# A change to a kernel

A Trainium2 kernel in raw Bass. Each change is traced through the code before it is run; then its result is given, and at the end why.

## The inputs

From the reference program:

~~~python
D_MODEL = 1024
BATCH = 1
SEQ = 256
DEPTH = 1
A_HEADS = 4
A_HEAD_DIM = 128
A_WIDTH = A_HEADS * A_HEAD_DIM
A_CHUNK = 128
B_WIDTH = 512
B_KERNEL = 31
C_HEADS = 8
C_NOPE = 64
C_ROPE = 32
C_QK_DIM = C_NOPE + C_ROPE
C_VDIM = 64
C_Q_RANK = 384
C_KV_RANK = 256
Q_BLOCK = 128
ROPE_THETA = 10000.0
N_BRANCHES = 3
N_EXPERTS = 16
EXPERT_FF = 1536
CAPACITY_FACTOR = 2
EPS = 1e-6
IN_SIZES = (
    A_WIDTH,
    A_WIDTH,
    A_WIDTH,
    A_WIDTH,
    4 * A_HEADS,
    2 * B_WIDTH,
    C_Q_RANK,
    C_KV_RANK,
    C_ROPE,
    N_BRANCHES * D_MODEL,
)
IN_WIDTH = int(sum(IN_SIZES))
IN_OFFSETS = tuple(int(o) for o in np.cumsum(IN_SIZES)[:-1])
DEPTH_2 = 2
N_A = DEPTH_2 // 2
N_B = DEPTH_2 - N_A
CHUNK = 128
D_GATE = D_MODEL
N_GROUPS = 8
GROUP_DIM = D_GATE // N_GROUPS
N_HEADS = 8
HEAD_DIM = 64
V_DIM = 2 * HEAD_DIM
QK_WIDTH = N_HEADS * 2 * HEAD_DIM
V_WIDTH = N_HEADS * V_DIM
D_FF = int(math.ceil(8 * D_MODEL / 3 / 256) * 256)
_drawn_inputs = setup_inputs
def setup_inputs(seed=0):
    out = dict(first_inputs(seed))
    for name, value in second_inputs(seed + 1).items():
        if name != "x":
            out[name + "_2"] = value
    return out
def setup_inputs(seed=0):
    import zlib
    import numpy as np
    out = dict(_drawn_inputs(seed))
    spreads = {}
    factors = {'a_norm_g': 25.452,
     'conv_ln_g': 19.686,
     'conv_ln_b': 19.896,
     'cq_norm_g': 8.0,
     'ckv_norm_g': 8.0,
     'q_norm_g': 8.0,
     'k_norm_g': 5.775,
     'a_v_norm_2': 66.96,
     'b_norm_2': 11.618,
     'b_lambda_2': 6.084,
     'b_subln_2': 95.764,
     'conv_b': 3.9,
     'ffn_norm_g': 8.0,
     'a_b_sp_2': 23.208,
     'ffn_norm_2': 3.753,
     'a_norm_2': 6.074,
     'kv_norm_2': 2.894}
    for name, (base, spread) in spreads.items():
        noise = np.random.default_rng([zlib.crc32(name.encode()), seed]).standard_normal(out[name].shape)
        drawn = base * np.exp(spread * noise) if base else spread * noise
        out[name] = __import__('jax').numpy.asarray(drawn.astype(out[name].dtype))
    for name, factor in factors.items():
        out[name] = (out[name] * factor).astype(out[name].dtype)
    return out
~~~

## The kernel

This version passes the check below. Parts that the changes do not touch are left out, as marked.

~~~python
from contextlib import ExitStack
import concourse.bass as bass
from concourse import mybir
F32 = mybir.dt.float32
F32R = mybir.dt.float32r
ALU = mybir.AluOpType
ACT = mybir.ActivationFunctionType
AX = mybir.AxisListType
P = 128
SEQ = 256
T = SEQ // P
D = 1024
DC = D // P
EPS = 1e-6
BANK = 512
# ... lines 16 to 34 left out
D_FF = 2816
# ... lines 36 to 39 left out
COLS = {}
# ... lines 41 to 51 left out
CONSTS = {}
# ... lines 53 to 60 left out
class Stream:
    def __init__(self, ctx, nc, name, ring, bufs):
# ... lines 63 to 68 left out
        self.used = ctx.enter_context(nc.semaphore(f"{name}_used"))
# ... lines 70 to 75 left out
    def add(self, pieces, by_dve=False):
# ... lines 77 to 80 left out
        if by_dve:
# ... lines 82 to 95 left out
    def split_hi(self, act, g):
        if g >= len(self.pieces):
            return
        n = self.size(g)
        act.wait_ge(self.landed[g % self.slots], self.arrive[g])
        if g >= self.bufs:
            act.wait_ge(self.used, g - self.bufs + 1)
        act.activation(self.hi[:, g % self.bufs, 0:n], self.ring[:, g % self.slots, 0:n],
                       ACT.Copy).then_inc(self.hi_ready, 1)
    def split_lo(self, eng, g):
        if g >= len(self.pieces):
            return
        n = self.size(g)
        eng.wait_ge(self.hi_ready, g + 1)
        eng.tensor_tensor(self.lo[:, g % self.bufs, 0:n], self.ring[:, g % self.slots, 0:n],
                          self.hi[:, g % self.bufs, 0:n].bitcast(F32),
                          ALU.subtract).then_inc(self.lows[g][0], 1)
# ... lines 113 to 119 left out
def dense_granule(pe, st, g, outs, hi, lo, k0, n, first, last, turned=None, part=None):
# ... lines 121 to 125 left out
    for k in range(begin, end):
        if turned is not None:
            pe.wait_ge(turned[0], turned[1][k0 + k])
        for t in range(T):
            mm = three_products(pe, outs[t], hi[:, k0 + k, t * P:(t + 1) * P], lo[:, k0 + k, t * P:(t + 1) * P],
                                whi[:, k, :], wlo[:, k, :], first and k == 0, last and k == nk - 1)
    if end == nk:
        mm.then_inc(st.used, 1)
# ... lines 134 to 161 left out
def chunks(w, k0, nk, n0, n):
    return w[k0 * P:(k0 + nk) * P, n0:n0 + n].rearrange("(k p) n -> p k n", p=P)
# ... lines 164 to 172 left out
def mixer(nc, m, I):
    with ExitStack() as ctx:
        def sb(name, shape, dt=F32):
            return ctx.enter_context(nc.sbuf_tensor("sb_" + name, shape, dt))
        def sem(name):
            return ctx.enter_context(nc.semaphore(name))
        ring = sb("mix_ring", [P, 3, 2048])
        st = Stream(ctx, nc, "mix", ring[:, :, :], 2)
# ... lines 181 to 183 left out
        def dense(name, w, k_chunks, per, n0, n, by_dve=False):
            blocks[name] = [(st.add([(0, per, n, chunks(w, k, per, n0, n))], by_dve), k, per, n)
                            for k in range(0, k_chunks, per)]
        w_in = I["w_in"][0]
        dense("cq", w_in, DC, 4, Z_CQ, C_QR, True)
        dense("ckv", w_in, DC, 4, Z_CKV, C_KVR + C_ROPE, True)
        dense("g", w_in, DC, 8, Z_G, 4 * A_HEADS, True)
        dense("ug", w_in, DC, 4, Z_UG, B_W, True)
        dense("ua", w_in, DC, 4, Z_UA, B_W, True)
        for j in range(2):
            dense(f"uq{j}", I["w_uq"][0], C_QR // P, 3, j * 384, 384)
        for j in range(2):
            dense(f"ukv{j}", I["w_ukv"][0], C_KVR // P, 2, j * 512, 512)
        for name, n0 in (("q", Z_Q), ("k", Z_K), ("v", Z_V), ("o", Z_O)):
            dense(name, w_in, DC, 4, n0, A_W)
        for j in range(6):
            dense(f"gt{j}", w_in, DC, 4, Z_GTS + j * 512, 512)
        for br, w in (("a", I["w_a_out"][0]), ("b", I["w_b_out"][0]), ("c", I["w_c_out"][0])):
            for h in range(2):
                dense(f"y{br}{h}", w, 4, 4, h * 512, 512)
        for h in range(2):
            dense(f"out{h}", I["w_out"][0], DC, 4, h * 512, 512)
        order = list(blocks)
# ... lines 207 to 349 left out
        parity = {name: i % 2 for i, name in enumerate(order)}
# ... lines 351 to 354 left out
        by_dve = {"g"} | {f"y{b}{h}" for b in "abc" for h in range(2)} | {"out0", "out1"}
        evac_at, na, nd = {}, 0, 0
        for name in order:
            if name in by_dve:
# ... lines 359 to 387 left out
        def _(act):
            first = P + 8
            act.dma_start(m.consts[:, 0:first], I["c_consts"][:, 0:first]).then_inc(const_in, 16)
            act.dma_start(m.cols[:, :], I["v_cols"]).then_inc(const_in, 16)
            act.dma_start(m.consts[:, first:], I["c_consts"][:, first:]).then_inc(rows_in, 16)
# ... lines 393 to 395 left out
            st.split_hi(act, 0)
            act.wait_ge(const_in, 32)
            norm_hi_act(act, m, 0, NB4, xhi, col(m, "mix"), xhi_ready, 0)
            for g in range(1, lookahead):
                st.split_hi(act, g)
# ... lines 401 to 403 left out
            for what, v in steps:
                if what == "split":
                    st.split_hi(act, v)
                elif what == "evac" and v not in by_dve and v != "ua":
                    b = zbanks(v)
                    n = blocks[v][0][3]
                    act.wait_ge(st.used, last_gran(v) + 1)
# ... lines 411 to 422 left out
                    else:
# ... lines 424 to 437 left out
                        else:
                            j = int(v[2])
                            act.wait_ge(hss_ready, 1)
                            dsts = [gt[:, t, j // 2, (j % 2) * BANK:(j % 2 + 1) * BANK] for t in range(T)]
# ... lines 442 to 499 left out
                elif what == "b4":
# ... lines 501 to 506 left out
                    act.wait_ge(st.used, last_gran("gt5") + 1)
# ... lines 508 to 516 left out
        def _(pe):
# ... lines 518 to 520 left out
            for what, v in steps:
                if what == "gran":
# ... lines 523 to 525 left out
                    if i == 0 and part != (2, 4):
                        at = order.index(name)
                        if at >= 2:
                            pe.wait_ge(*evac_at[order[at - 2]])
# ... lines 530 to 677 left out
        def _(dve):
# ... lines 679 to 685 left out
            st.split_lo(dve, 0)
            dve.wait_ge(const_in, 32)
            norm_lo_dve(dve, m, 0, NB4, xhi, xlo, col(m, "mix"), xhi_ready, xlo_ready, 0)
            for g in range(1, lookahead):
                st.split_lo(dve, g)
            dve.wait_ge(m.rstd_ready, 1)
            dve.wait_ge(rows_in, 48)
            for what, v in steps:
                if what == "split":
                    if st.lows[v][0] is st.lo_dve:
                        st.split_lo(dve, v)
# ... lines 697 to 706 left out
                elif what == "evac" and (v in by_dve or v == "ua"):
                    b = zbanks(v)
                    dve.wait_ge(st.used, last_gran(v) + 1)
# ... lines 710 to 719 left out
                    elif v[0] == "y":
# ... lines 721 to 723 left out
                        for t in range(T):
                            dst = merged[:, t, h * BANK:(h + 1) * BANK] if br == 0 else ytmp[:, t, :]
                            ins = dve.scalar_tensor_tensor(dst, gt[:, t, br, h * BANK:(h + 1) * BANK], 1.0, ps[:, b[t], :],
# ... lines 727 to 729 left out
                        if br > 0:
                            for t in range(T):
                                dst = merged[:, t, h * BANK:(h + 1) * BANK]
# ... lines 733 to 738 left out
                    else:
                        h = int(v[3])
                        for t in range(T):
                            ins = dve.tensor_tensor(m.x[:, t, h * BANK:(h + 1) * BANK], ps[:, b[t], :],
                                                    m.x[:, t, h * BANK:(h + 1) * BANK], ALU.add)
# ... lines 744 to 777 left out
                elif what == "conv":
                    w0, _ = COLS["conv_w"]
                    for c in range(4):
                        if v == 0:
                            dve.wait_ge(upad_ready, c + 1)
                            ins = dve.tensor_scalar(conv[:, c, :], upad[:, c, 0:SEQ], m.cols[:, w0 + c:w0 + c + 1],
                                                    col(m, "conv_b")[:, c:c + 1], ALU.mult, ALU.add)
                        else:
                            dve.wait_ge(conv_step, 4 * (v - 1) + c + 1)
                            w = w0 + v * 4 + c
# ... lines 788 to 919 left out
        def _(pool):
# ... lines 921 to 930 left out
            for what, v in steps:
                if what == "split":
                    if st.lows[v][0] is st.lo_pool:
                        st.split_lo(pool, v)
# ... lines 935 to 970 left out
def experts(nc, m, I, st):
    with ExitStack() as ctx:
        def sb(name, shape, dt=F32):
            return ctx.enter_context(nc.sbuf_tensor("sb_" + name, shape, dt))
        def sem(name):
            return ctx.enter_context(nc.semaphore(name))
# ... lines 977 to 996 left out
        at = CONSTS["causal"][0]
        xgs = m.consts[:, at:at + DC * CAP].rearrange("p (k c) -> p k c", k=DC)
        hotgs = sb("hotgs", [P, T, J, CAP])
        at = CONSTS["anti"][0]
        gs = m.consts[:, at:at + SEQ]
# ... lines 1002 to 1012 left out
        used, xgs_ready, g_ps, gs_ready, sg_ready, h_ready, hT_ps, hT_ready, y_act, y_dve, scattered = (
# ... lines 1014 to 1019 left out
        def _(sp):
# ... lines 1021 to 1025 left out
            with sp.Fori(1, N_EXP) as e:
                for i in range(NS):
                    sp.wait_ge(used, e * NS + (i + 1 - NS))
                    load_expert(sp, m, I, e, i)
            sp.wait_ge(used, (N_EXP - 1) * NS + EARLY)
# ... lines 1031 to 1033 left out
        def _(act):
# ... lines 1035 to 1049 left out
            with act.Fori(0, N_EXP) as e:
# ... lines 1051 to 1054 left out
                act.wait_ge(used, e * NS + 4)
                act.activation(sg[:, :], ps[:, GATE, 0:FJ], ACT.Silu).then_inc(sg_ready, 1)
                act.wait_ge(used, e * NS + 10)
                act.activation(ysb[:, 0:BANK], ps[:, DOWN[0], :], ACT.Copy).then_inc(y_act, 1)
            act.wait_ge(scattered, N_EXP)
            for h in range(2):
                act.activation(m.x[:, 0, h * BANK:(h + 1) * BANK], ps[:, ACC[h], :], ACT.Copy)
        @block.tensor
        def _(pe):
# ... lines 1064 to 1071 left out
            for t in range(T):
                for h in range(2):
                    pe.matmul(ps[:, ACC[2 * t + h], :], m.ident, m.x[:, t, h * BANK:(h + 1) * BANK], start=True, stop=True)
# ... lines 1075 to 1095 left out
            with pe.Fori(0, N_EXP) as e:
# ... lines 1097 to 1101 left out
                for i in range(8):
# ... lines 1103 to 1108 left out
                    mm.then_inc(used, 1)
# ... lines 1110 to 1114 left out
                for i in range(4):
# ... lines 1116 to 1121 left out
                    mm.then_inc(used, 1)
                pe.wait_ge(y_act, e + 1)
                pe.wait_ge(y_dve, e + 1)
                for t in range(T):
                    for h in range(2):
                        mm = pe.matmul(ps[:, ACC[2 * t + h], :], gs[:, t * P:(t + 1) * P], ysb[:, h * BANK:(h + 1) * BANK],
# ... lines 1128 to 1130 left out
        def _(dve):
# ... lines 1132 to 1178 left out
            with dve.Fori(0, N_EXP) as e:
                dve.wait_ge(sg_ready, e + 1)
                dve.wait_ge(used, e * NS + 8)
# ... lines 1182 to 1184 left out
                dve.wait_ge(used, e * NS + 12)
                dve.tensor_copy(ysb[:, BANK:], ps[:, DOWN[1], :]).then_inc(y_dve, 1)
            dve.wait_ge(scattered, N_EXP)
            for h in range(2):
                dve.tensor_copy(m.x[:, 1, h * BANK:(h + 1) * BANK], ps[:, ACC[2 + h], :])
        @block.gpsimd
        def _(pool):
            norm_pool(pool, m, 1)
            def take(e):
                pool.tensor_copy(xgs[:, :, :], xgT[:, :, bass.ds(e * CAP, CAP)]).then_inc(xgs_ready, 1)
                pool.tensor_copy(hotgs[:, :, :, :],
                                 hotg[:, :, bass.ds(e, 1), :].to_broadcast([P, T, J, CAP])).then_inc(xgs_ready, 1)
            pool.wait_ge(hotg_ready, T)
            pool.wait_ge(xg_act, DC // 2)
            pool.wait_ge(xg_dve, DC // 2)
            take(0)
            with pool.Fori(0, N_EXP - 1) as e:
                pool.wait_ge(used, e * NS + 8)
                take(e + 1)
FW = 256
FN = D_FF // FW
FC = FW // P
def second_stream(m, ctx, nc, I):
    st = Stream(ctx, nc, "net", m.ring[:, :].rearrange("p (s n) -> p s n", n=2048), 3)
    at = {}
    def dense(name, w, n0, by_dve=()):
        at[name] = [st.add([(0, 4, BANK, chunks(w, k, 4, n0, BANK))], k in by_dve) for k in (0, 4)]
    def ffn(l):
        gu, down = I["ffn_w_gu_2"][l], I["ffn_w_down_2"][l]
        at[f"ffn{l}"] = len(st.pieces)
        def gate_up(b):
            for k in (0, 4):
                st.add([(0, 4, FW, chunks(gu, k, 4, b * FW, FW)), (4 * FW, 4, FW, chunks(gu, k, 4, D_FF + b * FW, FW))],
                       by_dve=l == 1 and b == 0)
        for b in range(FN):
            gate_up(b)
            if b >= 1:
# ... lines 1222 to 1234 stand in the diff
            at[f"o{h}"].append(st.add([(0, 4, BANK, chunks(I["b_w_o_2"][0], k, 4, h * BANK, BANK))], by_dve=True))
    ffn(1)
    return st, at
def add_to_x(dve, m, st, at, name, banks, h, done=None):
    dve.wait_ge(st.used, at[name][-1] + 1)
    for t in range(T):
        dst = m.x[:, t, h * BANK:(h + 1) * BANK]
        ins = dve.tensor_tensor(dst, m.ps[:, banks[t], :], dst, ALU.add)
    if done is not None:
        ins.then_inc(done, 1)
def gmlp(nc, m, I, st, at, use):
    with ExitStack() as ctx:
        def sb(name, shape, dt=F32):
            return ctx.enter_context(nc.sbuf_tensor("sb_" + name, shape, dt))
        def sem(name):
            return ctx.enter_context(nc.semaphore(name))
        ps = m.ps
        ut, vt = sb("g_u", [P, T, D]), sb("g_v", [P, T, D])
        wsp, gain = sb("wsp", [P, G_GROUPS, P]), sb("g_gain", [P, D])
        bst, bmv, bvar, brs = sb("g_bst", [P, T, 2, 6]), sb("g_bmv", [P, T, 2]), sb("g_bvar", [P, T]), sb("g_brs", [P, T])
        tmp = sb("g_tmp", [P, G_GROUPS, T, P])
        wsp_in, gain_in, wsp_ready = sem("wsp_in"), sem("gain_in"), sem("wsp_ready")
        z_act, var_ready, rs_ready, v_ready, sp_ps, mix_ready, mixT_ps, mhi, mlo, out_read = (
            sem(s) for s in ("g_z_act", "g_var_ready", "g_rs_ready", "g_v_ready", "sp_ps", "g_mix_ready", "g_mixT_ps",
                             "g_mhi", "g_mlo", "g_out_read"))
        dve_step, tmp_ready = sem("g_dve_step"), sem("g_tmp_ready")
        xhi_ready, xlo_ready = sem("g_xhi_ready"), sem("g_xlo_ready")
        order = ["v0", "v1", "u0", "u1"]
        first = at["v0"][0]
        last = at["go1"][-1]
        look = 2
        NB = [4, 5, 6, 7]
        block = ctx.enter_context(nc.Block())
        def zb(i):
            return [2 * (i % 2) + t for t in range(T)]
        @block.sync
        def _(sp):
            sp.dma_start(wsp[:, :, :], I["w_spT"]).then_inc(wsp_in, 16)
            sp.dma_start(gain[:, :], I["a_v_norm_2"][0].partition_broadcast(P)).then_inc(gain_in, 16)
            for g in range(first + st.slots, last + 1 + st.slots):
                st.load(sp, g)
        @block.scalar
        def _(act):
            st.split_hi(act, first)
            norm_hi_act(act, m, use, NB, m.xhi, col(m, "gmlp"), xhi_ready, 0)
            st.split_hi(act, first + 1)
            norm_act(act, m, use)
            for i in range(BANK // P):
                act.activation(m.zero[:, i * P:(i + 1) * P], m.ident, ACT.Copy, scale=0.0)
            for i, name in enumerate(order):
                for g in at[name]:
                    st.split_hi(act, g + look)
                if i == 0:
                    act.wait_ge(m.rstd_ready, use + 1)
                act.wait_ge(st.used, at[name][-1] + 1)
                for t in range(T):
                    dst = (vt, ut)[i // 2][:, t, (i % 2) * BANK:(i % 2 + 1) * BANK]
                    act.activation(dst, ps[:, zb(i)[t], :], ACT.Gelu_apprx_tanh, scale=m.rstd[:, t:t + 1]).then_inc(z_act, 1)
            for half, name in ((0, "go0"), (1, "go1")):
                for c in range(4 * half, 4 * half + 4):
                    act.wait_ge(mixT_ps, c // 2 + 1)
                    act.activation(m.xhi[:, c, :], turned_ps(m, [0, 1, 2, 3], c), ACT.Copy).then_inc(mhi, 1)
                for g in at[name]:
                    st.split_hi(act, g + look)
        @block.gpsimd
        def _(pool):
            pool.wait_ge(wsp_in, 16)
            pool.tensor_tensor(wsp[:, :, :], wsp[:, :, :],
# ... lines 1303 to 1309 stand in the diff
                    pool.tensor_scalar(bvar[:, :], bmv[:, :, 1], EPS, None, ALU.add).then_inc(rs_ready, 1)
                    pool.wait_ge(rs_ready, 1)
                    pool.tensor_tensor(brs[:, :], bvar[:, :], m.half[:, 0:T], ALU.pow).then_inc(rs_ready, 1)
        @block.tensor
        def _(pe):
            turn_tokens(pe, m, m.x, NB)
            for i, name in enumerate(order):
                if i >= 2:
                    pe.wait_ge(z_act, T * (i - 1))
                for j, g in enumerate(at[name]):
                    dense_granule(pe, st, g, [ps[:, b, :] for b in zb(i)], m.xhi, m.xlo, 4 * j, BANK, j == 0, j == 1,
                                  (xlo_ready, range(1, DC + 1)) if i == 0 else None)
                    if name == "u1" and j == 0:
                        pe.wait_ge(v_ready, T)
                        pe.wait_ge(wsp_ready, 1)
                        for q in range(G_GROUPS):
                            mm = pe.matmul(ps[:, 4 + q // 2, (q % 2) * SEQ:(q % 2 + 1) * SEQ], wsp[:, q, :],
                                           vt[:, :, q * P:(q + 1) * P], start=True, stop=True)
                            if q % 2:
                                mm.then_inc(sp_ps, 1)
            def turn(half):
                pe.wait_ge(z_act, (3 + half) * T)
                for b in (2 * half, 2 * half + 1):
                    pe.wait_ge(mix_ready, 2 * b + 2)
                    for cc in range(2):
                        for t in range(T):
                            c = 2 * b + cc
                            mm = pe.transpose(ps[:, b, cc * SEQ + t * P:cc * SEQ + (t + 1) * P], ut[:, t, c * P:(c + 1) * P], m.ident)
                    mm.then_inc(mixT_ps, 1)
            for h in range(2):
                for j, g in enumerate(at[f"go{h}"]):
                    if h == 0:
                        turn(j)
                    dense_granule(pe, st, g, [ps[:, 4 + 2 * h + t, :] for t in range(T)], m.xhi, m.xlo, 4 * j, BANK,
                                  j == 0, j == 1, (mlo, range(1, DC + 1)) if h == 0 else None)
        @block.vector
        def _(dve):
            n_step = [0]
            def link(ins):
                n_step[0] += 1
                ins.then_inc(dve_step, 1)
# ... lines 1351 to 1357 stand in the diff
                    dve.tensor_tensor(m.xlo[:, c, :], turned_ps(m, [0, 1, 2, 3], c), m.xhi[:, c, :].bitcast(F32),
                                      ALU.subtract).then_inc(mlo, 1)
            for i in range(2):
                dve.wait_ge(z_act, T * (i + 1))
                for t in range(T):
                    ins = dve.bn_stats(bst[:, t, i, :], vt[:, t, i * BANK:(i + 1) * BANK])
            link(ins)
            for t in range(T):
                ins = dve.bn_aggr(bmv[:, t, :], bst[:, t, :, :].rearrange("p i s -> p (i s)"))
            ins.then_inc(var_ready, 1)
            dve.wait_ge(rs_ready, 2)
            for t in range(T):
                dve.tensor_scalar(vt[:, t, :], vt[:, t, :], bmv[:, t, 0:1], brs[:, t:t + 1], ALU.subtract,
                                  ALU.mult).then_inc(v_ready, 1)
            dve.wait_ge(gain_in, 16)
            for half in range(2):
                groups = range(4 * half, 4 * half + 4)
                for q in groups:
                    dve.wait_ge(sp_ps, q // 2 + 1)
                    dve.tensor_tensor(tmp[:, q, :, :], ps[:, 4 + q // 2, (q % 2) * SEQ:(q % 2 + 1) * SEQ].rearrange("p (t d) -> p t d", t=T),
                                      gain[:, q * P:(q + 1) * P].unsqueeze(1).to_broadcast([P, T, P]), ALU.mult).then_inc(tmp_ready, 1)
                if half == 1:
                    low_half(0)
                dve.wait_ge(z_act, (3 + half) * T)
                dve.wait_ge(tmp_ready, 4 * half + 4)
                for q in groups:
                    sl = slice(q * P, (q + 1) * P)
                    dve.scalar_tensor_tensor(ut[:, :, sl], tmp[:, q, :, :], col(m, "b_sp")[:, q:q + 1], ut[:, :, sl],
                                             ALU.add, ALU.mult).then_inc(mix_ready, 1)
            low_half(1)
            for h in range(2):
                add_to_x(dve, m, st, at, f"go{h}", [4 + 2 * h + t for t in range(T)], h)
def swiglu(nc, m, I, st, at, l, use):
    with ExitStack() as ctx:
        def sb(name, shape, dt=F32):
            return ctx.enter_context(nc.sbuf_tensor(f"sb_f{l}_" + name, shape, dt))
        def sem(name):
            return ctx.enter_context(nc.semaphore(f"f{l}_" + name))
# ... lines 1396 to 1398 left out
        xhi_ready, xlo_ready, silu_ready, ft_ready, turn_ps, ahi_ready, alo_ready, sums_ready = (
            sem(s) for s in ("xhi_ready", "xlo_ready", "silu_ready", "ft_ready", "turn_ps", "ahi_ready", "alo_ready", "sums_ready"))
        g0 = at[f"ffn{l}"]
        n_gran = 3 * FN
# ... lines 1403 to 1405 left out
        ROUND, BLOCKS = 6, 2
        TURNS = (FN - 3) // BLOCKS
        look = 2
        def shift(it, n):
            return 0 if isinstance(it, int) and it == 0 else it * n
        def w_hi(act, i, it):
            g = g0 + i
            n = st.size(g)
            act.wait_ge(st.landed[g % st.slots], shift(it, 16 * len(st.pieces[g])) + st.arrive[g])
            act.wait_ge(st.used, shift(it, ROUND) + (g - st.bufs + 1))
# ... lines 1416 to 1418 left out
        def w_lo(eng, i, it):
            g = g0 + i
            n = st.size(g)
            eng.wait_ge(st.hi_ready, shift(it, ROUND) + (g + 1))
            eng.tensor_tensor(st.lo[:, g % st.bufs, 0:n], st.ring[:, g % st.slots, 0:n],
                              st.hi[:, g % st.bufs, 0:n].bitcast(F32), ALU.subtract).then_inc(st.lows[g][0], 1)
        def lo_done(eng, i, it):
            s, n = st.lows[g0 + i]
            eng.wait_ge(s, shift(it, 2 if is_down(i) else 4) + n)
        def gu_index(b):
            return 0 if b == 0 else 2 + 3 * (b - 1)
        def down_index(b):
            return 4 + 3 * b if b < FN - 1 else n_gran - 1
        block = ctx.enter_context(nc.Block())
        @block.sync
        def _(sp):
            def load(i, it):
                g = g0 + i
                lo_done(sp, i - st.slots, it)
# ... lines 1438 to 1440 left out
            def pieces(i, it):
                if is_down(i):
                    b = (i - 2) // 3
                    src = I["ffn_w_down_2"][l, bass.ds(it * (BLOCKS * FW) + b * FW, FW), :].rearrange("(k p) n -> p k n", p=P)
# ... lines 1445 to 1447 left out
                return [(a * 4 * FW, 4, FW, rows[:, bass.ds(it * (BLOCKS * FW) + (a * D_FF + b * FW), FW)]
# ... lines 1449 to 1459 left out
        def _(act):
# ... lines 1461 to 1464 left out
            def part(b, it):
                i = gu_index(b)
                for r in range(3 if b else 2):
                    if i + r + look < n_gran:
                        w_hi(act, i + r + look, it)
                    else:
                        st.split_hi(act, g0 + n_gran)
                    if r == 1:
                        act.wait_ge(st.used, shift(it, ROUND) + (g0 + i + 2))
                        for t in range(T):
                            act.activation(sg[:, t, :], ps[:, GU[t], 0:FW], ACT.Silu, scale=m.rstd[:, t:t + 1]).then_inc(silu_ready, 1)
                act.wait_ge(turn_ps, shift(it, BLOCKS) + (b + 1))
# ... lines 1477 to 1479 left out
            with act.Fori(0, TURNS) as it:
                for b in range(1, 1 + BLOCKS):
                    part(b, it)
            for b in range(FN - 2, FN):
                part(b, 0)
            st.split_hi(act, g0 + n_gran + 1)
        @block.gpsimd
        def _(pool):
            norm_pool(pool, m, use)
            for i in range(look, 2 + look):
                w_lo(pool, i, 0)
            with pool.Fori(0, TURNS) as it:
                for r in range(ROUND):
                    if not is_down(2 + look + r):
                        w_lo(pool, 2 + look + r, it)
            for i in range(2 + look + ROUND * TURNS, n_gran):
                if not is_down(i):
                    w_lo(pool, i, 0)
            for g in range(g0 + n_gran, min(g0 + n_gran + look, len(st.pieces))):
                if st.lows[g][0] is st.lo_pool:
                    st.split_lo(pool, g)
        @block.tensor
        def _(pe):
            turn_tokens(pe, m, m.x, NB)
            def gate_up(b, it):
                for j in range(2):
                    i = gu_index(b) + j
                    lo_done(pe, i, it)
                    whi, wlo = [x[:, (g0 + i) % st.bufs, :].rearrange("p (a k n) -> p k a n", a=2, n=FW) for x in (st.hi, st.lo)]
                    for k in range(4):
                        c = 4 * j + k
                        if b == 0:
                            pe.wait_ge(xlo_ready, c + 1)
                        for t in range(T):
# ... lines 1514 to 1525 stand in the diff
                            at_, al_ = ahi[:, k, t * P:(t + 1) * P], alo[:, k, t * P:(t + 1) * P]
                            out = ps[:, ACC[2 * t + h], :]
                            for a, w in ((at_, whi), (at_, wlo), (al_, whi)):
# ... lines 1529 to 1535 stand in the diff
                    for t in range(T):
                        mm = pe.transpose(ps[:, TURN, c * SEQ + t * P:c * SEQ + (t + 1) * P], ft[:, t, c * P:(c + 1) * P], m.ident)
                mm.then_inc(turn_ps, 1)
            gate_up(0, 0)
            for b in ACC:
                pe.matmul(ps[:, b, :], m.zero[:, 0:P], m.zero[:, :], start=True, stop=True)
            turn(0, 0)
            with pe.Fori(0, TURNS) as it:
                for b in range(1, 1 + BLOCKS):
# ... lines 1545 to 1554 stand in the diff
            norm_lo_dve(dve, m, use, NB, m.xhi, m.xlo, gain, xhi_ready, xlo_ready, 0)
            if l == 1:
                w_lo(dve, 1, 0)
            def part(b, it):
                i = gu_index(b)
                for r in range(3 if b else 2):
                    if i + r + look < n_gran and is_down(i + r + look):
                        w_lo(dve, i + r + look, it)
                for t in range(T):
                    dve.wait_ge(silu_ready, shift(it, T * BLOCKS) + (T * b + t + 1))
                    dve.scalar_tensor_tensor(ft[:, t, :], ps[:, GU[t], FW:], m.rstd[:, t:t + 1], sg[:, t, :], ALU.mult,
                                             ALU.mult).then_inc(ft_ready, 1)
                dve.wait_ge(ahi_ready, shift(it, BLOCKS) + (b + 1))
                dve.tensor_tensor(alo[:, :, :].rearrange("p c s -> p (c s)"), ps[:, TURN, :],
                                  ahi[:, :, :].rearrange("p c s -> p (c s)").bitcast(F32), ALU.subtract).then_inc(alo_ready, 1)
            dve.wait_ge(m.rstd_ready, use + 1)
            part(0, 0)
            with dve.Fori(0, TURNS) as it:
                for b in range(1, 1 + BLOCKS):
                    part(b, it)
            for b in range(FN - 2, FN):
                part(b, 0)
            for g in range(g0 + n_gran, min(g0 + n_gran + look, len(st.pieces))):
                if st.lows[g][0] is st.lo_dve:
                    st.split_lo(dve, g)
            for t in range(T):
                dve.wait_ge(*((sums_ready, 1), (st.used, g0 + n_gran))[t])
                for h in range(2):
                    dst = m.x[:, t, h * BANK:(h + 1) * BANK]
                    dve.tensor_tensor(dst, ps[:, ACC[2 * t + h], :], dst, ALU.add)
def diff_attention(nc, m, I, st, at, use):
    with ExitStack() as ctx:
        def sb(name, shape, dt=F32):
            return ctx.enter_context(nc.sbuf_tensor("sb_" + name, shape, dt))
        def sem(name):
            return ctx.enter_context(nc.semaphore(name))
# ... lines 1591 to 1610 left out
        order = ["q0", "k0", "w0", "q1", "k1", "w1"]
        fill = [[("q1", 0, None), ("q1", 1, None)]]
        fill += [[(name, j, (0, 1)), (name, j, (1, 4))]
                 for name, j in (("k1", 0), ("k1", 1), ("w1", 0), ("w1", 1), ("o0", 0), ("o1", 0))]
        fill += [[None, ("o0", 1, (0, 2))], [None, ("o1", 1, (0, 2))]]
        tail = (("o0", 1, (2, 4)), ("o1", 1, (2, 4)))
        first, last = at["q0"][0], at["o1"][-1]
        look = 2
        NB = [4, 5, 6, 7]
        QK, S, AO = 4, (5, 6), 7
        SCALE = float(D_DIM) ** -0.5
        slopes = [2.0 ** (-8.0 * (h + 1) / D_HEADS) for h in range(D_HEADS)]
        spans = [slice(0, P), slice(P, 3 * P)]
        block = ctx.enter_context(nc.Block())
        def zb(name):
            i = order.index(name) if name in order else int(name[1])
            return [2 * (i % 2) + t for t in range(T)]
        def z_done(name):
            return T * (order.index(name) + 1)
        splits = [[8, 9], [10], [11], [12], [13], [14], [15], [16], []]
        @block.sync
        def _(sp):
            sp.dma_start(dist[:, :], I["c_late"][:, 0:3 * P]).then_inc(dist_in, 16)
            sp.dma_start(lam_in_[:, :], I["v_lam"]).then_inc(lam_in, 16)
            for g in range(first + st.slots, last + 1 + st.slots):
                st.load(sp, g)
        @block.scalar
        def _(act):
            def evac(name):
                act.wait_ge(st.used, at[name][-1] + 1)
                for t in range(T):
                    dst = {"q": qt, "k": kt, "w": vt}[name[0]][:, t, int(name[1]) * BANK:(int(name[1]) + 1) * BANK]
                    act.activation(dst, ps[:, zb(name)[t], :], ACT.Copy, scale=m.rstd[:, t:t + 1]).then_inc(z_act, 1)
            for b in range(4):
                act.wait_ge(m.xturn_ps, 4 * use + b + 1)
                for hi, name in ((m.xhi, "bq"), (khi, "kv")):
# ... lines 1647 to 1659 stand in the diff
                    act.wait_ge(qk_ps, s + 1)
                    if s >= 1:
                        act.wait_ge(s_ps, s)
                    act.activation(qkT[:, :, :].rearrange("p a s -> p (a s)"), ps[:, QK, :], ACT.Copy).then_inc(qkT_ready, 1)
                if s >= 1:
                    act.wait_ge(aT_ps, s)
                    act.activation(eT[:, :], ps[:, S[0], 0:3 * P], ACT.Copy).then_inc(aT_ready, 1)
                    if fill[s - 1][1][0] in order and fill[s - 1][1][1] == 1:
                        evac(fill[s - 1][1][0])
                for g in splits[s] if s >= 1 else splits[0][:1]:
                    st.split_hi(act, first + g)
                if s >= 1:
                    act.wait_ge(o_ps, s)
                    for t in range(T):
                        act.activation(on[:, t, :], ps[:, AO, t * P:(t + 1) * P], ACT.Square,
                                       scale=sm[:, (s - 1) % 2, 4 + t:5 + t], accum_out=ost[:, 0, t:t + 1]).then_inc(osum_ready, 1)
                if s < D_HEADS:
                    act.wait_ge(mx_ready, s + 1)
                    for i in range(2):
                        for t in range(T):
                            act.activation(e[:, i, spans[t]], e[:, i, spans[t]], ACT.Exp, bias=mx[:, 1, 2 * i + t:2 * i + t + 1],
                                           scale=SCALE, accum_out=sm[:, s % 2, 2 * i + t:2 * i + t + 1]).then_inc(e_ready, 1)
                if s >= 1:
                    act.wait_ge(oT_ps, s)
                    act.activation(yhi[:, s - 1, :], ps[:, AO, SEQ:], ACT.Copy, scale=sub[:, 0:1]).then_inc(ohi, 1)
                else:
                    st.split_hi(act, first + splits[0][1])
        @block.gpsimd
        def _(pool):
            n_step = [0]
            def link(ins):
                n_step[0] += 1
                ins.then_inc(pool_step, 1)
                pool.wait_ge(pool_step, n_step[0])
            def bias_of(h):
# ... lines 1695 to 1704 stand in the diff
            for s in range(1, D_HEADS + 1):
                pool.wait_ge(osum_ready, T * s)
                link(pool.tensor_scalar(ost[:, 1, :], ost[:, 0, :], 1.0 / D_V, EPS, ALU.mult, ALU.add))
                pool.tensor_tensor(ost[:, 2, :], ost[:, 1, :], m.half[:, 0:T], ALU.pow).then_inc(ors_ready, 1)
                if s + 1 < D_HEADS:
                    bias_of(s + 1)
        @block.tensor
        def _(pe):
            def granule(name, j, part=None):
                if j == 0 and name[0] == "o":
                    pe.wait_ge(z_act, z_done(("k1", "w1")[int(name[1])]))
                elif j == 0 and order.index(name) >= 2:
                    pe.wait_ge(z_act, z_done(order[order.index(name) - 2]))
                if name[0] == "o":
                    pe.wait_ge(olo, 4 * j + (part[1] if part else 4))
                hi, lo = {"q": (m.xhi, m.xlo), "o": (yhi, ylo)}.get(name[0], (khi, klo))
                turned = {"q0": (xlo_ready, [4 * (c // 2) + c % 2 + 1 for c in range(DC)]),
                          "k0": (xlo_ready, [4 * (c // 2) + c % 2 + 3 for c in range(DC)])}.get(name)
                dense_granule(pe, st, at[name][j], [ps[:, b, :] for b in zb(name)], hi, lo, 4 * j, BANK, j == 0, j == 1, turned, part)
            turn_tokens(pe, m, m.x, NB)
            for name in order[:3]:
                for j in range(2):
                    granule(name, j)
            pe.wait_ge(xlo_ready, 2 * DC)
            for s in range(D_HEADS + 1):
                if s < D_HEADS:
                    pe.wait_ge(z_act, z_done("k1" if s >= 4 else "k0"))
                    if s >= 1:
                        pe.wait_ge(qkT_ready, s)
                    for a, src in ((0, qt), (1, kt)):
                        for t in range(T):
                            mm = pe.transpose(ps[:, QK, a * SEQ + t * P:a * SEQ + (t + 1) * P], src[:, t, s * P:(s + 1) * P], m.ident)
                    mm.then_inc(qk_ps, 1)
                if s >= 1:
# ... lines 1739 to 1754 left out
                if s >= 1:
# ... lines 1756 to 1759 left out
                    pe.wait_ge(z_act, z_done("w1" if h >= 4 else "w0"))
# ... lines 1761 to 1773 left out
        def _(dve):
# ... lines 1775 to 1796 left out
            st.split_lo(dve, first + splits[0][0])
            for s in range(D_HEADS + 1):
# ... lines 1799 to 1826 left out
                for g in splits[s] if s >= 1 else splits[0][1:]:
                    st.split_lo(dve, first + g)
            for h in range(2):
                add_to_x(dve, m, st, at, f"o{h}", zb(f"o{h}"), h)
# ... lines 1831 to 1856 left out
def program(nc, I, out):
    m = Shared()
    with ExitStack() as ctx:
        def sb(name, shape, dt=F32):
            return ctx.enter_context(nc.sbuf_tensor("sb_" + name, shape, dt))
        def sem(name):
            return ctx.enter_context(nc.semaphore(name))
        m.ps = ctx.enter_context(nc.psum_tensor("ps", [P, 8, BANK], F32))
# ... lines 1865 to 1872 left out
        st, at = second_stream(m, ctx, nc, I)
# ... lines 1874 to 1877 left out
        m.zero = sb("zero", [P, BANK], F32R)
        gmlp(nc, m, I, st, at, 2)
        swiglu(nc, m, I, st, at, 0, 3)
        diff_attention(nc, m, I, st, at, 4)
        swiglu(nc, m, I, st, at, 1, 5)
        final_norm(nc, m, I, out, 6)
_INS = ["x", "w_in", "w_a_out", "w_b_out", "w_uq", "w_ukv", "w_c_out", "w_out", "w_router", "w_e_gate", "w_e_up",
        "w_e_down", "a_w_in_2", "a_v_norm_2", "a_w_out_2", "ffn_w_gu_2", "ffn_w_down_2", "kv_w_2",
        "b_w_q_2", "b_w_o_2", "final_norm_2"]
def constants():
# ... lines 1888 to 1893 left out
    turn = lambda y: y.reshape(T, P, 16).transpose(1, 0, 2).reshape(P, T * 16)
    c = {
# ... lines 1896 to 1898 left out
        "cos": turn(np.cos(ang)), "sin": turn(np.sin(ang)),
# ... lines 1900 to 1922 left out
def kernel(**inputs):
# ... lines 1924 to 1928 left out
    I = {n: nc.dram_tensor(n, a.shape, mybir.dt.from_np(a.dtype), kind="ExternalInput").ap() for n, a in arrays.items()}
# ... lines 1930 to 1932 left out
~~~

## The check

Each version is built for the chip and then run in the instruction-level simulator with its race detector on. The run must end, and the outputs must be finite and agree with the reference within bounds. A version can fail by a data race, a semaphore race, a deadlock, NaN or inf, wrong values, a read of memory that it has not written, or a refusal by the build. The simulator fills memory that was never written with NaN and refuses most reads of bytes that still belong to an earlier tile.

## Change 1, to the kernel above

~~~diff
--- before.py
+++ after.py
@@ -1222,13 +1222,13 @@
                 st.add([(0, FC, D, chunks(down, (b - 1) * FC, FC, 0, D))], by_dve=True)
         st.add([(0, FC, D, chunks(down, (FN - 1) * FC, FC, 0, D))], by_dve=True)
     for name, n0 in (("v0", D), ("v1", D + BANK), ("u0", 0), ("u1", BANK)):
-        dense(name, I["a_w_in_2"][0], n0, by_dve=(0, 4) if name == "v0" else ())
+        dense(name, I["a_w_in_2"][0], n0, by_dve=(0, 4) if name[0] == "v" else ())
     for h in range(2):
         dense(f"go{h}", I["a_w_out_2"][0], h * BANK)
     ffn(0)
     for h in range(2):
         for name, w, n0 in (("q", I["b_w_q_2"][0], 0), ("k", I["kv_w_2"], 0), ("w", I["kv_w_2"], D)):
-            dense(f"{name}{h}", w, n0 + h * BANK, by_dve=(4,) if name + str(h) == "q0" else (0, 4) if h == 1 and name != "q" else ())
+            dense(f"{name}{h}", w, n0 + h * BANK, by_dve=(0, 4) if name + str(h) == "q0" or h == 1 and name != "q" else ())
     at["o0"], at["o1"] = [], []
     for k in (0, 4):
         for h in range(2):
@@ -1303,7 +1303,7 @@
                                const(m, "upto").unsqueeze(1).to_broadcast([P, G_GROUPS, P]), ALU.mult).then_inc(wsp_ready, 1)
             norm_pool(pool, m, use)
             for i, name in enumerate(order + ["go0", "go1"]):
-                for g in at[name]:
+                for g in at[name] if i else []:
                     st.split_lo(pool, g + look)
                 if name == "v1":
                     pool.wait_ge(var_ready, 1)
@@ -1351,7 +1351,8 @@
                 dve.wait_ge(dve_step, n_step[0])
             st.split_lo(dve, first)
             norm_lo_dve(dve, m, use, NB, m.xhi, m.xlo, col(m, "gmlp"), xhi_ready, xlo_ready, 0)
-            st.split_lo(dve, first + 1)
+            for i in range(1, 4):
+                st.split_lo(dve, first + i)
             def low_half(half):
                 for c in range(4 * half, 4 * half + 4):
                     dve.wait_ge(mhi, 2 * (c // 2) + 2)
@@ -1514,12 +1515,13 @@
                             mm = three_products(pe, ps[:, GU[t], :], m.xhi[:, c, t * P:(t + 1) * P], m.xlo[:, c, t * P:(t + 1) * P],
                                                 whi[:, k, :, :], wlo[:, k, :, :], c == 0, c == DC - 1)
                     mm.then_inc(st.used, 1)
-            def down(b, it):
+            def down(b, it, tiles=range(T)):
                 i = down_index(b)
-                lo_done(pe, i, it)
-                pe.wait_ge(alo_ready, shift(it, BLOCKS) + (b + 1))
+                if 0 in tiles:
+                    lo_done(pe, i, it)
+                    pe.wait_ge(alo_ready, shift(it, BLOCKS) + (b + 1))
                 whi, wlo = [x[:, (g0 + i) % st.bufs, :].rearrange("p (k n) -> p k n", n=D) for x in (st.hi, st.lo)]
-                for t in range(T):
+                for t in tiles:
                     for k in range(FC):
                         for h in range(2):
                             hs = slice(h * BANK, (h + 1) * BANK)
@@ -1529,7 +1531,8 @@
                                 mm = pe.matmul(out, a, w[:, k, hs], start=False, stop=True, skip_group_check=True)
                     if b == FN - 1 and t == 0:
                         mm.then_inc(sums_ready, 1)
-                mm.then_inc(st.used, 1)
+                if T - 1 in tiles:
+                    mm.then_inc(st.used, 1)
             def turn(b, it):
                 pe.wait_ge(ft_ready, shift(it, T * BLOCKS) + T * (b + 1))
                 for c in range(FC):
@@ -1545,10 +1548,13 @@
                     gate_up(b, it)
                     down(b - 1, it)
                     turn(b, it)
-            for b in range(FN - 2, FN):
-                gate_up(b, 0)
-                down(b - 1, 0)
-                turn(b, 0)
+            gate_up(FN - 2, 0)
+            down(FN - 3, 0)
+            turn(FN - 2, 0)
+            gate_up(FN - 1, 0)
+            down(FN - 2, 0, (0,))
+            turn(FN - 1, 0)
+            down(FN - 2, 0, (1,))
             down(FN - 1, 0)
         @block.vector
         def _(dve):
@@ -1647,13 +1653,15 @@
                     for c in (2 * b, 2 * b + 1):
                         act.activation(hi[:, c, :], turned_ps(m, NB, c), ACT.Copy,
                                        scale=col(m, name)[:, c:c + 1]).then_inc(xhi_ready, 1)
+            st.split_hi(act, first + look)
             norm_act(act, m, use)
             act.wait_ge(lsum_ready, 1)
             act.activation(lam[:, 2:4], lam[:, 0:2], ACT.Exp).then_inc(lexp_ready, 1)
             act.wait_ge(m.rstd_ready, use + 1)
             for name in order[:3]:
                 for g in at[name]:
-                    st.split_hi(act, g + look)
+                    if g > first:
+                        st.split_hi(act, g + look)
                 evac(name)
             for s in range(D_HEADS + 1):
                 if s < D_HEADS:
@@ -1695,10 +1703,10 @@
                 if h >= 2:
                     pool.wait_ge(mx_ready, h - 1)
                 pool.tensor_scalar(bias[:, h % 2, :], dist[:, :], slopes[h] / SCALE, None, ALU.mult).then_inc(bias_ready, 1)
+            st.split_lo(pool, first + look)
             norm_pool(pool, m, use)
-            for name in order[:3]:
-                for g in at[name]:
-                    st.split_lo(pool, g + look)
+            for g in range(first + 1, at["w0"][-1] + 1):
+                st.split_lo(pool, g + look)
             pool.wait_ge(dist_in, 16)
             bias_of(0)
             bias_of(1)
~~~

### Trace

1. Hunks in the diff's order.
   - `second_stream`: `by_dve` becomes true for both v1 granules and for q0's first granule, which moves their `lows` pairs to `lo_dve`.
   - gmlp Pool: the trip `i == 0` splits nothing.
   - gmlp Vector: one `split_lo` of `first + 1` becomes three, for `first + 1` to `first + 3`.
   - swiglu PE, `down`: a `tiles` argument; the two waits run only with tile 0, and the `st.used` increment only with tile 1.
   - swiglu PE, tail: `down(FN - 2)` is cut in two around `turn(FN - 1)`. This touches `ahi`, `alo`, the TURN and ACC banks, `turn_ps` and `st.used`.
   - diff_attention Scalar: `split_hi(first + look)` moves ahead of `norm_act`.
   - diff_attention Pool: `split_lo(first + look)` moves ahead of `norm_pool`.

2. gmlp coverage. Let G be `first`: v0 = G, G+1; v1 = G+2, G+3; u0 = G+4, G+5; u1 = G+6, G+7; go0 = G+8, G+9; go1 = G+10, G+11. Pool now runs trips 1 to 5, splitting `g + look`, which is G+4 to G+13. Vector splits G to G+3. The flags name v0 and v1 as Vector's and the rest as Pool's; G+12 and G+13 are ffn0's first granules, where `l == 1 and b == 0` is false. Each granule is split once, by the engine its `lows` pair names, and each semaphore is raised in granule order.

3. Can Vector now hang on G+3 before it reaches `bn_stats`? `split_lo` waits for `hi_ready >= G+4`. Scalar's `split_hi(G+3)` waits for `used >= G+3-3+1 = G+1`, so PE must have finished granule G. That granule needs `xlo_ready` up to 8, raised by `norm_lo_dve`, and Vector's split of G. Both stand earlier in Vector's queue. Scalar reaches the split in its first loop trip, before its `rstd_ready` wait. PE goes from G+1 to G+2 with no `z_act` wait, since `i >= 2` is false. No cycle forms.

4. Is `lo` overwritten early? G+3 takes slot (G+3)%3, which is G's. `hi_ready >= G+4` follows Scalar's wait on `used >= G+1`, and `used` is attached to G's last matmul. Pool's G+4 likewise follows `used >= G+2`. Slots are safe.

5. Boundary from swiglu 0 to attention. With F = `at["q0"][0]` = g0+33, the loop `if st.lows[g][0] is st.lo_dve` now gives both F and F+1 to Vector, and the Pool loop skips both. Scalar splits F in `part(10)` at r = 2 (29+2+2 = 33) and F+1 after the last part, waiting for `used >= g0+31` and `g0+32`. Neither depends on Vector's later work on F or F+1. Then Pool covers F+2, followed by `g` from F+1 to F+5, that is F+3 to F+7 (k0, w0, q1). Scalar does F+2, then skips only `g == first`. Vector's `splits` begin at 8, so k1, w1 and the o granules stay its own. Coverage is exact.

6. Does the move ahead of the norms block anything? `split_hi(F+2)` waits for `used >= F`, met when ffn0 is finished. It stands after the `xhi` copies, which need only PE's turns. Pool's split waits on that Scalar instruction, which precedes `norm_act`. This closes.

7. swiglu tail indices, FN = 11. `gu_index(10) = 29`, `down_index(9) = 31`, `down_index(10) = 32`. The new PE order is: gate_up(10) on granules 29 and 30 (`used` reaches g0+31), down(9) tile 0, turn(10), down(9) tile 1 (`used` g0+32), down(10) (`used` g0+33).

8. Can turn(10) wait for ever? It needs `ft_ready >= 22`. Vector's `part(10)` first runs `w_lo` on 31 and 32. Granule 32 needs Scalar's `used >= g0+30`, reached by gate_up(10)'s first half. `silu_ready` needs `used >= g0+31`, reached by its second half. Nothing there needs down(9) to be finished. The tile 1 half has no waits of its own, but tile 0 waited earlier in the same queue for the same weights. Its missing `used` increment in the first half appears in the second. No deadlock.

9. TURN bank itself: turn(10) overwrites turn(9)'s data. down(9) tile 0 waited for `alo_ready >= 10`, raised after Vector read TURN and after `ahi_ready >= 10`. This is ordered.

10. What does turn(10) release? Its last transpose carries `mm.then_inc(turn_ps, 1)`, bringing `turn_ps` to 11. Scalar stands at `act.wait_ge(turn_ps, shift(it, BLOCKS) + (b + 1))` with b = 10, the value 11. Its following lines, 1477 to 1479, are left out, but Vector waits on their product, `ahi_ready >= 11`, and then subtracts the whole `ahi` from the whole TURN bank into `alo[:, :, :]`.

11. How many copies of `ahi` and `alo` exist? Vector's operand `alo[:, :, :].rearrange("p c s -> p (c s)")` is paired with `ps[:, TURN, :]`, 512 columns, and FC × SEQ = 2 × 256 = 512. The whole tensor is therefore one block's worth. PE reads `ahi[:, k, t * P:(t + 1) * P]` and `alo[...]` with no index on b. Both are single buffers.

12. What kept block 10's write off block 9's reads before the change? turn(10) followed all of down(9). The Trainium skill (TensorE: Matmul & The Clock Gate) says that matmuls start and finish in program order, so `turn_ps = 11` proved that both tiles of down(9) were finished. No separate wait for `ahi` or `alo` was required.

13. Now down(9, tile 1) is issued after turn(10). It reads `ahi[:, 0:2, 128:256]` and `alo[:, 0:2, 128:256]` in 2 × 2 × 3 = 12 matmuls of 512 columns. Meanwhile `turn_ps = 11` lets Scalar refill `ahi`, and `ahi_ready = 11` lets Vector rewrite all of `alo`. In Vector's printed `part` there is no wait on `st.used` or any other PE signal between `ahi_ready` and that write.

14. Could a printed wait still order them? Scalar's last wait on `used` before `turn_ps` in part(10) comes from `split_hi(g0 + 33)` and asks for g0+31. The end of down(9) is g0+32, raised only by tile 1. Scalar's later wait for g0+32, in `split_hi(g0 + n_gran + 1)`, comes after the part. The `ahi_ready` chain carries nothing from tile 1. Only an unseen wait on `used` in lines 1477 to 1479 could order it, and the former order gave no need for one.

15. Is overlap real in time? PE starts tile 1 directly behind the transposes, and Scalar's copy needs only `turn_ps`. Twelve full-width products run while a 512-column copy and then a 512-column subtract execute. Values in tokens 128 to 255 would also mix block 10's activations with block 9's weights, but the unordered access comes first.

16. Forecast. The granule reassignment, the moved splits and the semaphore counts close. The fault is in the swiglu tail, first met in ffn 0: PE's second half of down(9) reads single-buffered `ahi` and `alo` while Scalar and Vector rewrite them for block 10, with no ordering in the printed lines. Wrong values would be a consequence; a data race should be reported first. The remaining doubt is the three omitted Scalar lines.

Verdict before the run: it fails with a data race (chance of passing: 8 in 100).

### Result

The version failed with a data race.

~~~text
RaceCondition: Single-core race (core 0)
WRITE(sb_f0_ahi) without proper synchronization with prior op READ(sb_f0_ahi) which is PE instruction #4423, but this WRITE is only synchronized with PE instructions through #4418.
Prior Instruction I-4730 :  PE Matmult out=[dt.float32@ps_set+1536:[[4096, 128], [1, 512]]] in=[dt.float32r@net_wlo_set+2560:[[6144, 128], [1, 512]], dt.float32r@sb_f0_ahi_set+128:[[512, 128], [1, 128]]] start_tensor_calc=False stop_tensor_calc=True tile_size=(128, 128) tile_position=(0, 0) 
Current Instruction I-4255 : ACT Activation wait:S[f0_turn_ps]>=11 out=[dt.float32r@sb_f0_ahi_set:[[512, 128], [1, 512]]] in=[dt.float32@ps_set+3072:[[4096, 128], [1, 512]], 0, 1, 0] func=ActivationFunctionType.Copy  update:S[f0_ahi_ready]++1
~~~

## Trying a fix

Step 13 found it; step 12 names the lost order. The message's WRITE is Scalar's `ahi` refill, waiting only for `f0_turn_ps` >= 11, synchronized through PE #4418; the READ #4423 belongs to `down(FN - 2, 0, (1,))`. Repair: Scalar must await that half's `st.used`, covering Vector's `alo` too.

~~~diff
--- before.py
+++ after.py
@@ -1476,4 +1476,6 @@
                             act.activation(sg[:, t, :], ps[:, GU[t], 0:FW], ACT.Silu, scale=m.rstd[:, t:t + 1]).then_inc(silu_ready, 1)
                 act.wait_ge(turn_ps, shift(it, BLOCKS) + (b + 1))
+                if b == FN - 1:
+                    act.wait_ge(st.used, g0 + down_index(b - 1) + 1)
                 act.activation(ahi[:, :, :].rearrange("p c s -> p (c s)"), ps[:, TURN, :], ACT.Copy).then_inc(ahi_ready, 1)
             act.wait_ge(m.rstd_ready, use + 1)
~~~

`down_index(9)` is 31, so Scalar waits for `used` g0+32, raised by the last matmul of tile 1. Vector's `alo` write follows through `ahi_ready`. Tile 1 needs nothing from block 10's refill, so no cycle forms; `down(10)` raises g0+33 only after `alo_ready` 11, after this wait. Both halves and the early `turn(10)` stay. The remaining risk is a second fault in the moved splits, whose counts close in the trace. Chance of passing: 90 in 100.

The patched version passed the check.

The run confirms that waiting for tile 1's `st.used` closes the race; the patched version was not run on a chip. This is a cure. "Scalar must await" is too strong: second copies of `ahi` and `alo`, or `turn(FN - 1, 0)` after tile 1, would also do; the latter takes the cut of `down(FN - 2)` back. The wait gives up the refill's overlap with tile 1, holding back even tile 0's half.

## Why change 1 failed

`ahi` and `alo` have one copy each, and only PE issue order made `turn_ps` stand for "block 9 read". That rule comes from the code; the in-order completion of matmuls comes from the Trainium skill's TensorE page. Before the change, the turn followed both tiles. A chip could give wrong values too: the skill calls engines unsynchronised, so tile 1 could multiply block 10's activations (not run).

The trace in hindsight. The forecast was right. Steps 12 to 14 decided it. Step 3 is false: "That granule needs `xlo_ready` up to 8". Granule G has k0 = 0 and four chunks, so it waits up to 4; 8 belongs to G+1. Its no-cycle finding stands. Step 14 rested on Scalar lines left out; the message settles that they add no ordering wait on `used`. The trace's second overlap, Vector rewriting `alo` while tile 1 reads it, is not reported; in the patched version Vector's write follows tile 1 through `ahi_ready`. The patched version keeps the moved splits, so its run found no fault in them in the simulator.

To carry over. When work is moved behind an instruction on the same queue, list what that instruction's increment lets other engines overwrite. Check that whatever the moved work still reads of it is kept safe in another way, by a wait before the overwrite or by a second copy.
